# Modulated convolution module and gated convolutional feed-forward block in float32

A Trainium2 kernel in Tile, and a series of changes to it. Each change is traced through the code, then its result is given.

The kernel takes 1024 tokens of width 1024 in two blocks of 512 through a modulated pointwise, 31-tap depthwise and pointwise convolution path, then through a gated feed-forward path of 22 channel pairs. Each product with `w1`, `w2`, `wup` and `wdn` is formed from high and low float32r halves with three TensorE matmuls into PSUM banks, and part of the feed-forward products goes through Strassen-type combinations in `up_both` and `down_strassen`. ScalarE, VectorE and GpSimd split operands and apply the taps and norms, ScalarE and VectorE evacuate PSUM, while the sync queue moves weights and spilled tiles between DRAM and SBUF. Tags such as `A`, `U`, `raw`, `W` and `R` share fixed numbers of slots, and the pools `py`, `pm`, `pn2` and `pu1`, `pat`, `pn` follow one another in the same bytes. Tile derives the semaphores from the reads and writes, and `tc.issue_after` adds a few ordering edges.

## The inputs

The reference program's inputs, by name, type and shape:

~~~text
x: float32 [1, 1024, 1024]
c: float32 [1, 1024]
mod_w: float32 [1, 1024, 6144]
mod_b: float32 [1, 6144]
norm_pre_mix: float32 [1, 1024]
norm_post_mix: float32 [1, 1024]
norm_pre_ffn: float32 [1, 1024]
norm_post_ffn: float32 [1, 1024]
a_pw1_w: float32 [1, 1024, 2048]
a_pw1_b: float32 [1, 2048]
a_dw_w: float32 [1, 31, 1024]
a_dw_b: float32 [1, 1024]
a_ln_g: float32 [1, 1024]
a_ln_b: float32 [1, 1024]
a_pw2_w: float32 [1, 1024, 1024]
a_pw2_b: float32 [1, 1024]
b_group_w: float32 [0, 4, 256, 256]
b_group_b: float32 [0, 1024]
b_scale: float32 [0, 1024]
c_in_w: float32 [0, 1024, 3072]
c_conv_w: float32 [0, 3, 1024]
c_out_w: float32 [0, 1024, 1024]
f_up_w: float32 [1, 1024, 5632]
f_dw_w: float32 [1, 3, 5632]
f_dw_b: float32 [1, 5632]
f_down_w: float32 [1, 2816, 1024]
~~~

## The kernel

This version passes the check below.

~~~python
from contextlib import ExitStack
import concourse.bass as bass
import concourse.tile as tile
from concourse import mybir
from concourse.masks import make_identity
from concourse._compat import with_exitstack
F32 = mybir.dt.float32
F32R = mybir.dt.float32r
AF = mybir.ActivationFunctionType
ALU = mybir.AluOpType
PSUM = bass.MemoryType.PSUM
DRAM = bass.MemoryType.DRAM
P = 128
T = 1024
D = 1024
F = 2816
KD = D // P
NB = 2
TB = T // NB
NT = TB // P
NPAIR = F // P
NSTD = 10
BOTH = range(15, 20)
CHUNKS0 = ((10, 16), (16, 22))
AHEAD = 4
CHUNKS1 = ((0, 8), (8, 16), (16, 22))
CW = 31
EARLY = 2
POOL_TAPS1 = 9
POOL_TAPS = 7
SHARED = 4
PAD = CW - 1
RMS_EPS = 1e-6
LN_EPS = 1e-5
_OFF = {}
_n = 0
for _name, _w in (
    ("c", KD), ("mb_shm", KD), ("mb_scm", KD), ("mb_shf", KD), ("mb_scf", KD), ("pre_mix", KD), ("pre_ffn", KD), ("b1", 2 * KD), ("dww", KD * CW), ("dwb", KD),
    ("lng", KD), ("lnb", KD), ("fw", 2 * NPAIR * 3), ("fb", 2 * NPAIR),
):
    _OFF[_name] = _n
    _n += _w
NV = _n
@with_exitstack
def trunk_kernel(ctx, tc, x, vec, rows, mod_ch, mod_hp, w1, w2, wup, wdn, out):
    nc = tc.nc
    cst = ctx.enter_context(tc.tile_pool(name="cst", bufs=1))
    pa = ctx.enter_context(tc.tile_pool(name="pa", bufs=20))
    pu = ctx.enter_context(tc.tile_pool(name="pu", bufs=11))
    pr = ctx.enter_context(tc.tile_pool(name="pr", bufs=3))
    pw = ctx.enter_context(tc.tile_pool(name="pw", bufs=4))
    sm = ctx.enter_context(tc.tile_pool(name="sm", bufs=4))
    top = ctx.enter_context(ExitStack())
    right = ctx.enter_context(ExitStack())
    py = top.enter_context(tc.tile_pool(name="py", bufs=8))
    pu1 = right.enter_context(tc.tile_pool(name="pu1", bufs=8, side="right"))
    pq = right.enter_context(tc.tile_pool(name="pq", bufs=3, side="right"))
    pg = right.enter_context(tc.tile_pool(name="pg", bufs=1, side="right"))
    ps = ctx.enter_context(tc.tile_pool(name="ps", bufs=6, space=PSUM))
    pc = ctx.enter_context(tc.tile_pool(name="pc", bufs=2, space=PSUM))
    dr = ctx.enter_context(tc.tile_pool(name="dr", bufs=1, space=DRAM))
    uid = [0]
    def nm(s):
        uid[0] += 1
        return f"{s}_{uid[0]}"
    def bank():
        return ps.tile([P, 512], F32, tag="bank", name=nm("bank"))
    def cbank():
        return pc.tile([P, 512], F32, tag="cbank", name=nm("cbank"))
    def tA():
        return pa.tile([P, 2, 512], F32R, tag="A", name=nm("A"))
    def tAf():
        return pa.tile([P, 2, 512], F32, tag="A", name=nm("Af"))
    def tU():
        return pu.tile([P, PAD + 512], F32, tag="U", name=nm("U"))
    def tU1():
        return pu1.tile([P, PAD + 512], F32, tag="U1", name=nm("U1"))
    def tY():
        return py.tile([P, 1024], F32, tag="Y", name=nm("Y"))
    def small(n, tag):
        return sm.tile([P, n], F32, tag=tag, name=nm(tag))
    v = cst.tile([P, NV], F32, name="vecs")
    nc.sync.dma_start(v, vec)
    def V(name, i, n=1):
        o = _OFF[name] + i
        return v[:, o:o + n]
    vec_ = V
    ident = cst.tile([P, P], F32, name="ident")
    make_identity(nc, ident)
    ones = cst.tile([P, P], F32, name="ones")
    nc.gpsimd.memset(ones, 1.0)
    over_d = cst.tile([P, P], F32, name="over_d")
    nc.gpsimd.memset(over_d, 1.0 / D)
    first = cst.tile([P, 32], F32, name="first")
    nc.gpsimd.memset(first, 0.0)
    nc.gpsimd.memset(first[:, 0:1], 1.0)
    mhalf = cst.tile([P, 1], F32, name="mhalf")
    nc.gpsimd.memset(mhalf, -0.5)
    def rsqrt(dst, t, src, scale, eps):
        nc.gpsimd.tensor_scalar(t, src, scale, eps, op0=ALU.mult, op1=ALU.add)
        nc.gpsimd.tensor_tensor(dst, t, mhalf, op=ALU.pow)
    cz = pg.tile([P, KD, 32], F32, name="cz")
    nc.gpsimd.memset(cz, 0.0)
    nc.scalar.activation(cz[:, :, 0], V("c", 0, KD), AF.Silu)
    sh_m = cst.tile([P, KD], F32, name="sh_m")
    s_m = cst.tile([P, KD], F32, name="s_m")
    sh_f = cst.tile([P, KD], F32, name="sh_f")
    s_f = cst.tile([P, KD], F32, name="s_f")
    scb = cst.tile([P, 2, KD], F32, name="scb")
    nc.vector.tensor_scalar(scb[:, 0], V("mb_scm", 0, KD), 1.0, None, op0=ALU.add)
    nc.vector.tensor_scalar(scb[:, 1], V("mb_scf", 0, KD), 1.0, None, op0=ALU.add)
    dma = [None]
    def channel_vectors(k):
        ws = []
        for g in range(2):
            w = tAf().rearrange("p a b -> p (a b)") if k > 1 else tY()
            dma[0] = nc.sync.dma_start(w, mod_ch[k, g])
            ws.append(w)
        return ws
    def channel_partials(ws):
        bk = cbank()
        for g in range(2):
            for q in range(4):
                nc.tensor.matmul(
                    bk[32 * q:32 * q + 32, 0:256], cz[:, 4 * g + q], ws[g][:, 256 * q:256 * (q + 1)],
                    start=g == 0, stop=g == 1)
        part = tU()
        nc.scalar.copy(part[:, 0:256], bk[:, 0:256])
        return bk, part
    def channel_sums(k, bk, part):
        for g in range(2):
            nc.tensor.matmul(bk[:, 256 + g:257 + g], part[:, g * P:(g + 1) * P], ones[:, 0:1], start=True, stop=True)
        nc.vector.tensor_tensor(sh_m[:, k:k + 1], bk[:, 256:257], V("mb_shm", k), op=ALU.add)
        nc.vector.scalar_tensor_tensor(
            s_m[:, k:k + 1], bk[:, 257:258], scb[:, 0, k:k + 1], V("pre_mix", k), op0=ALU.add, op1=ALU.mult)
    def piece_loads(p, h):
        ws = []
        for q in range(4):
            w = tY()
            nc.sync.dma_start(w, mod_hp[p, h, q])
            ws.append(w)
        return ws
    def piece_partials(ws):
        bk = bank()
        for q in range(4):
            for e in range(2):
                kt = 2 * q + e
                g = kt % 4
                nc.tensor.matmul(
                    bk[32 * g:32 * g + 32, :], cz[:, kt], ws[q][:, e * 512:(e + 1) * 512],
                    start=kt < 4, stop=kt >= 4)
        part = tU()
        nc.scalar.copy(part[:, :512], bk)
        return part
    def into_channels(fin):
        def use(part, h):
            b = bank()
            for q in range(4):
                nc.tensor.matmul(b[:, q:q + 1], part[:, q * P:(q + 1) * P], ones[:, 0:1], start=True, stop=True)
            fin(b[:, 0:4], slice(4 * h, 4 * h + 4))
        return use
    def fin_sh(b, ks):
        nc.vector.tensor_tensor(sh_f[:, ks], b, V("mb_shf", 0, KD)[:, ks], op=ALU.add)
    def fin_s(b, ks):
        nc.vector.tensor_tensor(s_f[:, ks], b, scb[:, 1, ks], op=ALU.add)
        nc.vector.tensor_tensor(s_f[:, ks], s_f[:, ks], V("pre_ffn", 0, KD)[:, ks], op=ALU.mult)
    def row_sums(p, row, h, ws, g):
        hs = slice(h * 512, (h + 1) * 512)
        acc = tU()
        nc.gpsimd.memset(acc[:, :512], 0.0)
        nc.sync.dma_start(acc[0:1, :512], rows[row:row + 1, hs])
        for kt in range(KD):
            e = kt % 2
            nc.vector.scalar_tensor_tensor(
                acc[:, :512], ws[kt // 2][:, e * 512:(e + 1) * 512], cz[:, kt, 0:1], acc[:, :512], op0=ALU.mult, op1=ALU.add)
        def use():
            b = bank()
            nc.tensor.matmul(b, ones, acc[:, :512], start=True, stop=True)
            nc.vector.tensor_tensor(g[:, hs], b, g[:, hs], op=ALU.mult)
        return use
    def spread(row, name):
        g = (cst if name == "g_f" else pg).tile([P, D], F32, name=name)
        nc.sync.dma_start(g, rows[row:row + 1, :].to_broadcast([P, D]))
        return g
    def into_rows(row, norm_row, name):
        g = spread(norm_row, name)
        def early(part, h):
            nc.sync.dma_start(part[1:2, :512], rows[row:row + 1, h * 512:(h + 1) * 512])
        def use(part, h):
            hs = slice(h * 512, (h + 1) * 512)
            b = bank()
            nc.tensor.matmul(b, ones, part[:, :512], start=True, stop=True)
            nc.vector.tensor_tensor(g[:, hs], b, g[:, hs], op=ALU.mult)
        return g, early, use
    split_lo = [None]
    split_hi = [None]
    def split(dst, src, hi=nc.scalar, lo=nc.vector):
        if hi is nc.scalar:
            split_hi[0] = nc.scalar.activation(dst[:, 0], src, AF.Copy)
        else:
            hi.tensor_copy(dst[:, 0], src)
        split_lo[0] = lo.tensor_tensor(dst[:, 1], src, dst[:, 0].bitcast(F32), op=ALU.subtract)
    def weights(src, lo=nc.gpsimd):
        raw = pr.tile([P, 1024], F32, tag="raw", name=nm("raw"))
        dma[0] = nc.sync.dma_start(raw, src)
        w = pw.tile([P, 2, 1024], F32R, tag="W", name=nm("W"))
        split(w, raw, lo=lo)
        return w
    def mm3(o, l, r, start, stop):
        nc.tensor.matmul(o, l[0], r[0], start=start, stop=False)
        nc.tensor.matmul(o, l[0], r[1], start=False, stop=False)
        nc.tensor.matmul(o, l[1], r[0], start=False, stop=stop)
    def modulate_T(xs, s, sh, k, hi=nc.vector, lo=nc.vector):
        b = bank()
        for t in range(NT):
            nc.tensor.transpose(b[:, t * P:(t + 1) * P], xs[t][:, k * P:(k + 1) * P], ident)
        hf = tU()
        nc.scalar.activation(hf[:, :512], b, AF.Identity, bias=sh[:, k:k + 1], scale=s[:, k:k + 1])
        if hi is None:
            return hf[:, :512]
        a = tA()
        split(a, hf[:, :512], hi=hi, lo=lo)
        return a
    def load_norm(b):
        xs = []
        for t in range(NT):
            xt = tY()
            nc.sync.dma_start(xt, x[b * TB + t * P:b * TB + (t + 1) * P, :])
            xs.append(xt)
        for xt in xs:
            n = small(4, "n1")
            ss, r = n[:, 0:1], n[:, 2:3]
            junk = tAf()
            nc.scalar.activation(junk.rearrange("p a b -> p (a b)"), xt, AF.Square, accum_out=ss)
            rsqrt(r, n[:, 1:2], ss, 1.0 / D, RMS_EPS)
            nc.vector.tensor_scalar(xt, xt, r, None, op0=ALU.mult)
        return xs
    u = [[None] * KD for _ in range(NB)]
    tail = pg.tile([P, KD, PAD], F32, name="tail")
    def pw1_weights(j, lo=nc.gpsimd):
        return weights(w1[j], lo), weights(w1[KD + j], lo)
    def pw1_step(bks, ws, h, k):
        sl = slice(k * P, (k + 1) * P)
        for o, w in zip(bks, ws):
            mm3(o, (w[:, 0, sl], w[:, 1, sl]), (h[:, 0], h[:, 1]), k == 0, k == KD - 1)
    def glu(b, j, bks):
        ba, bg = bks
        sg = tU()
        nc.scalar.activation(sg[:, :512], bg, AF.Sigmoid, bias=V("b1", KD + j))
        ut = tU() if b == 0 else tU1()
        u[b][j] = ut
        if b == 0:
            nc.gpsimd.memset(ut[:, :PAD], 0.0)
        else:
            nc.scalar.copy(ut[:, :PAD], tail[:, j])
        if b == 0:
            nc.vector.scalar_tensor_tensor(
                ut[:, PAD:PAD + 512], ba, V("b1", j), sg[:, :512], op0=ALU.add, op1=ALU.mult)
        else:
            nc.scalar.activation(ut[:, PAD:PAD + 512], ba, AF.Identity, bias=V("b1", j))
            nc.gpsimd.tensor_tensor(ut[:, PAD:PAD + 512], ut[:, PAD:PAD + 512], sg[:, :512], op=ALU.mult)
        if b == 0:
            nc.scalar.copy(tail[:, j], ut[:, 512:512 + PAD])
    def pw1_half(b, ws, bks, g):
        for k in range(KD):
            pw1_step(bks[g:g + 1], ws[g:g + 1], hT[b][k], k)
    def pw1(b, j, ws=None):
        if ws is None:
            ws = pw1_weights(j)
        bks = [bank(), bank()]
        for g in range(2):
            pw1_half(b, ws, bks, g)
        glu(b, j, bks)
    late = []
    def conv(b, j, on_pool=0):
        ut, acc = u[b][j], cbank()
        k0 = on_pool
        def tap(k):
            return V("dww", j * CW + k)
        nc.scalar.activation(acc, ut[:, k0:k0 + 512], AF.Identity, bias=V("dwb", j), scale=tap(k0))
        def rest():
            acp = None
            for k in range(on_pool):
                q = pq.tile([P, 512], F32, tag="Q", name=nm("Q"))
                nc.scalar.activation(q, ut[:, k:k + 512], AF.Copy, scale=tap(k))
                if acp is None:
                    acp = q
                else:
                    nc.gpsimd.tensor_tensor(acp, acp, q, op=ALU.add)
            for k in range(k0 + 1, CW):
                nc.vector.scalar_tensor_tensor(acc, ut[:, k:k + 512], tap(k), acc, op0=ALU.mult, op1=ALU.add)
            if on_pool:
                nc.vector.tensor_tensor(ut[:, :512], acc, acp, op=ALU.add)
            else:
                nc.scalar.copy(ut[:, :512], acc)
        if b == 0:
            late.append(rest)
        else:
            rest()
        return ut
    def ln_norm(cs, t):
        st = small(12, "bn")
        bs = []
        for h in range(2):
            bk = bank()
            for q in range(4):
                nc.tensor.transpose(bk[:, q * P:(q + 1) * P], cs[4 * h + q][:, t * P:(t + 1) * P], ident)
            nc.vector.bn_stats(st[:, 6 * h:6 * h + 6], bk)
            bs.append(bk)
        n = small(8, "ln")
        mv, r, nmr = n[:, 0:2], n[:, 2:3], n[:, 3:4]
        nc.vector.bn_aggr(mv, st.rearrange("p (a b) -> p a b", b=6))
        rsqrt(r, n[:, 4:5], mv[:, 1:2], 1.0, LN_EPS)
        nc.vector.scalar_tensor_tensor(nmr, mv[:, 0:1], -1.0, r, op0=ALU.mult, op1=ALU.mult)
        z = tY()
        for h in range(2):
            nc.scalar.activation(z[:, h * 512:(h + 1) * 512], bs[h], AF.Identity, bias=nmr, scale=r)
        return z
    def ln_back(zs):
        vs = []
        for k in range(KD):
            bk = bank()
            for t in range(NT):
                nc.tensor.transpose(bk[:, t * P:(t + 1) * P], zs[t][:, k * P:(k + 1) * P], ident)
            vf = tU()
            nc.scalar.activation(vf[:, :512], bk, AF.Silu, bias=V("lnb", k), scale=V("lng", k))
            a = tA()
            split(a, vf[:, :512], hi=nc.vector)
            vs.append(a)
        return vs
    def over_channels(tiles):
        bk = cbank()
        for q in range(KD):
            g = q % 4
            nc.tensor.matmul(bk[32 * g:32 * g + 32, :], first, tiles[q], start=q < 4, stop=q >= 4)
        part = tU()
        nc.vector.tensor_copy(part[:, :512], bk)
        return part
    def ln_center(cs):
        cs = [c[:, :512] for c in cs]
        mu = cbank()
        nc.tensor.matmul(mu, over_d, over_channels(cs)[:, :512], start=True, stop=True)
        sq = []
        for c in cs:
            nc.vector.tensor_tensor(c, c, mu, op=ALU.subtract)
            q = tU()
            if len(sq) % 2 == 0:
                nc.scalar.activation(q[:, :512], c, AF.Square)
            else:
                nc.vector.tensor_tensor(q[:, :512], c, c, op=ALU.mult)
            sq.append(q[:, :512])
        return cs, sq
    def ln_rstd(sq):
        part = over_channels(sq)
        bk = cbank()
        for t in range(NT):
            nc.tensor.matmul(bk[:, t:t + 1], part[:, t * P:(t + 1) * P], over_d[:, 0:1], start=True, stop=True)
        n = small(8, "ln")
        nc.vector.tensor_scalar(n[:, 0:4], bk[:, 0:4], LN_EPS, None, op0=ALU.add)
        nc.gpsimd.tensor_tensor(n[:, 4:8], n[:, 0:4], mhalf.to_broadcast([P, 4]), op=ALU.pow)
        dg = tU()[:, :512].rearrange("p (a b) -> p a b", b=P)
        nc.vector.tensor_tensor(
            dg, ident.unsqueeze(1).to_broadcast([P, NT, P]), n[:, 4:8].unsqueeze(2).to_broadcast([P, NT, P]), op=ALU.mult)
        r = cbank()
        nc.tensor.matmul(r, ones, dg.rearrange("p a b -> p (a b)"), start=True, stop=True)
        return r
    def ln_swish(cs, r):
        vs = []
        for k in range(KD):
            vf = tU()
            nc.vector.tensor_tensor(vf[:, :512], cs[k], r, op=ALU.mult)
            nc.scalar.activation(vf[:, :512], vf[:, :512], AF.Silu, bias=V("lnb", k), scale=V("lng", k))
            a = tA()
            split(a, vf[:, :512], hi=nc.vector)
            vs.append(a)
        return vs
    def pointwise2(b, vs, b2, g_m, x2d):
        xs = [tY() for _ in range(NT)]
        ns = [small(12, "n2") for _ in range(NT)]
        def evacuate(t, h, y):
            hs = slice(h * 512, (h + 1) * 512)
            nc.vector.tensor_tensor(xs[t][:, hs], y, b2[:, hs], op=ALU.add)
            nc.scalar.activation(y, xs[t][:, hs], AF.Square, accum_out=ns[t][:, h:h + 1])
            nc.vector.tensor_tensor(xs[t][:, hs], xs[t][:, hs], g_m[:, hs], op=ALU.mult)
            if h == 0:
                return
            tok = b * TB + t * P
            n = ns[t]
            r, r2 = n[:, 4:5], n[:, 9:10]
            nc.gpsimd.tensor_tensor(n[:, 2:3], n[:, 0:1], n[:, 1:2], op=ALU.add)
            rsqrt(r, n[:, 3:4], n[:, 2:3], 1.0 / D, RMS_EPS)
            x2 = xs[t]
            for i in range(2):
                hs = slice(i * 512, (i + 1) * 512)
                xt = tU()
                nc.sync.dma_start(xt[:, :512], x[tok:tok + P, hs])
                nc.vector.scalar_tensor_tensor(x2[:, hs], x2[:, hs], r, xt[:, :512], op0=ALU.mult, op1=ALU.add)
                nc.scalar.activation(xt[:, :512], x2[:, hs], AF.Square, accum_out=n[:, 5 + i:6 + i])
            nc.sync.dma_start(x2d[tok:tok + P, :], x2)
            nc.gpsimd.tensor_tensor(n[:, 7:8], n[:, 5:6], n[:, 6:7], op=ALU.add)
            rsqrt(r2, n[:, 8:9], n[:, 7:8], 1.0 / D, RMS_EPS)
            nc.vector.tensor_scalar(x2, x2, r2, None, op0=ALU.mult)
        for h in range(2):
            ys = []
            for t in range(NT):
                ys.append(bank())
            ws = []
            for q in range(4):
                ws.append(weights(w2[h, :, 1024 * q:1024 * (q + 1)]))
            def step(t, k, last):
                w = ws[k // 2]
                sl = slice((k % 2) * 512, (k % 2 + 1) * 512)
                a = vs[k]
                ts = slice(t * P, (t + 1) * P)
                mm3(ys[t], (a[:, 0, ts], a[:, 1, ts]), (w[:, 0, sl], w[:, 1, sl]), k == 0, last)
            kk = KD if h == 0 else KD // 2
            for k in range(kk):
                for t in range(NT):
                    step(t, k, k == KD - 1)
            for t in range(NT):
                for k in range(kk, KD):
                    step(t, k, k == KD - 1)
                evacuate(t, h, ys[t])
        return xs
    def modulate_block(xs, s, sh, hi=nc.vector, lo=nc.vector):
        return [modulate_T(xs, s, sh, k, hi, lo) for k in range(KD)]
    halo = cst.tile([P, 2, NPAIR, 2], F32, name="halo")
    hv = cst.tile([P, 2, NPAIR, 2], F32, name="hv")
    def up_pair(b, jj, h2, lo_eng=nc.gpsimd, bank=bank, whole=True):
        cv = []
        ws = [weights(wup[g * NPAIR + jj], lo_eng) for g in range(2)]
        bks = [bank(), bank()]
        for g in range(2):
            for k in range(KD):
                sl = slice(k * P, (k + 1) * P)
                mm3(bks[g], (ws[g][:, 0, sl], ws[g][:, 1, sl]), (h2[k][:, 0], h2[k][:, 1]), k == 0, k == KD - 1)
        for g in range(2):
            i = g * NPAIR + jj
            bk = bks[g]
            o = _OFF["fw"] + i
            wk = [v[:, o + q * 2 * NPAIR:o + q * 2 * NPAIR + 1] for q in range(3)]
            t = tU()
            nc.scalar.activation(t[:, :512], bk, AF.Identity, bias=V("fb", i), scale=wk[2])
            nc.vector.scalar_tensor_tensor(t[:, 1:512], bk[:, 0:511], wk[1], t[:, 1:512], op0=ALU.mult, op1=ALU.add)
            nc.vector.scalar_tensor_tensor(t[:, 2:512], bk[:, 0:510], wk[0], t[:, 2:512], op0=ALU.mult, op1=ALU.add)
            if b + 1 < NB:
                nc.scalar.copy(halo[:, g, jj, :], bk[:, 510:512])
            if b > 0:
                nc.gpsimd.tensor_tensor(t[:, 0:2], t[:, 0:2], hv[:, g, jj, :], op=ALU.add)
            cv.append(t)
        s = tU()
        nc.scalar.activation(s[:, :512], cv[0][:, :512], AF.Silu)
        nc.vector.tensor_tensor(s[:, :512], s[:, :512], cv[1][:, :512], op=ALU.mult)
        if not whole:
            return s[:, :512]
        a = tA()
        split(a, s[:, :512])
        return a
    def halo_terms(lo, hi):
        n = hi - lo
        for g in range(2):
            o = _OFF["fw"] + g * NPAIR + lo
            w0 = v[:, o:o + n]
            w1_ = v[:, o + 2 * NPAIR:o + 2 * NPAIR + n]
            h0, h1 = halo[:, g, lo:hi, 0], halo[:, g, lo:hi, 1]
            d0, d1 = hv[:, g, lo:hi, 0], hv[:, g, lo:hi, 1]
            t = sm.tile([P, NPAIR], F32, tag="ht", name=nm("ht"), bufs=2)
            nc.gpsimd.tensor_tensor(t[:, :n], w0, h0, op=ALU.mult)
            nc.gpsimd.tensor_tensor(d0, w1_, h1, op=ALU.mult)
            nc.gpsimd.tensor_tensor(d0, d0, t[:, :n], op=ALU.add)
            nc.gpsimd.tensor_tensor(d1, w0, h1, op=ALU.mult)
    def down_spill(lo, hi, h, hid, lo_eng, yd):
        n = hi - lo
        ys = [bank() for _ in range(NT)]
        for q in range(n // 2):
            ww = weights(wdn[h, :, (lo // 2 + q) * 1024:(lo // 2 + q + 1) * 1024], lo_eng)
            for t in range(NT):
                ts = slice(t * P, (t + 1) * P)
                for e in range(2):
                    kk = 2 * q + e
                    a = hid[kk]
                    sl = slice(e * 512, (e + 1) * 512)
                    mm3(ys[t], (a[:, 0, ts], a[:, 1, ts]), (ww[:, 0, sl], ww[:, 1, sl]), kk == 0, kk == n - 1)
                if q == n // 2 - 1:
                    y = tU()[:, :512]
                    nc.scalar.copy(y, ys[t])
                    nc.sync.dma_start(yd[t * P:(t + 1) * P, h * 512:(h + 1) * 512], y)
    def hid_pair(sa, sb, a11, odd):
        T1, T2 = slice(0, 256), slice(256, 512)
        c = slice(256, 512) if odd else T1
        nc.scalar.activation(a11[:, 0, c], sa[:, T1], AF.Copy)
        nc.vector.tensor_tensor(a11[:, 1, c], sa[:, T1], a11[:, 0, c].bitcast(F32), op=ALU.subtract)
        a2 = tA()
        split(a2, sb)
        f = [tU()[:, :512] for _ in range(2)]
        G = nc.gpsimd
        G.tensor_tensor(f[0][:, T1], sa[:, T2], sb[:, T2], op=ALU.add)
        G.tensor_tensor(f[1][:, T1], sa[:, T1], sa[:, T2], op=ALU.subtract)
        G.tensor_tensor(f[0][:, T2], f[0][:, T1], sa[:, T1], op=ALU.subtract)
        G.tensor_tensor(f[1][:, T2], sb[:, T1], f[0][:, T2], op=ALU.subtract)
        ss = [tA(), tA()]
        for a, x in zip(ss, f):
            split(a, x, lo=G)
        def at(a, o):
            return lambda t: (a[:, 0, o + t * P:o + (t + 1) * P], a[:, 1, o + t * P:o + (t + 1) * P])
        return {
            "A11": at(a11, 256 if odd else 0), "A12": at(a2, 0), "A22": at(a2, 256),
            "S1": at(ss[0], 0), "S2": at(ss[0], 256), "S3": at(ss[1], 0), "S4": at(ss[1], 256)}
    def mm3g(o, l, r, start, stop, group):
        nc.tensor.matmul(o, l[0], r[0], start=start, stop=False, skip_group_check=group)
        nc.tensor.matmul(o, l[0], r[1], start=False, stop=False, skip_group_check=group)
        nc.tensor.matmul(o, l[1], r[0], start=False, stop=stop, skip_group_check=group)
    def both_operands(h2, xs, keep):
        V, G = nc.vector, nc.gpsimd
        spare = [pat.tile([P, 2, 512], F32R, tag="AT", name=nm("AT")) for _ in range(8)]
        def operand(x, lo, held=False):
            a = spare.pop() if spare and not held else tA()
            split(a, x, lo=lo)
            return a
        B = {"B11": h2[:4], "B21": h2[4:], "B22": [], "B1": [], "B2": [], "B3": [], "B4": []}
        for k in range(4):
            h11, h21 = h2[k].bitcast(F32), h2[k + 4].bitcast(F32)
            x12 = modulate_T(xs, s_f, sh_f, k, hi=None)
            nc.sync.dma_start(keep[k], x12)
            x22 = modulate_T(xs, s_f, sh_f, k + 4, hi=None)
            B["B22"].append(operand(x22, V, True))
            t1, t2, t3, t4 = [tU()[:, :512] for _ in range(4)]
            V.tensor_tensor(t1, x12, h11[:, 0], op=ALU.subtract)
            V.tensor_tensor(t1, t1, h11[:, 1], op=ALU.subtract)
            G.tensor_tensor(t3, x22, x12, op=ALU.subtract)
            V.tensor_tensor(t2, x22, t1, op=ALU.subtract)
            G.tensor_tensor(t4, h21[:, 0], t2, op=ALU.subtract)
            G.tensor_tensor(t4, t4, h21[:, 1], op=ALU.add)
            for n, x, lo in (("B1", t1, V), ("B2", t2, V), ("B3", t3, V), ("B4", t4, G)):
                B[n].append(operand(x, lo))
        return B
    def up_both(jj, B, hd):
        V, G = nc.vector, nc.gpsimd
        L, H = slice(0, 512), slice(512, 1024)
        raw = []
        for g in range(2):
            r = pr.tile([P, 1024], F32, tag="raw", name=nm("raw"))
            nc.sync.dma_start(r, wup[g * NPAIR + jj])
            raw.append(r)
        rg, rv = raw
        def operand(src, lo):
            n = src.shape[1]
            W = pw.tile([P, 2, 1024], F32R, tag="W", name=nm("W"))
            split(W[:, :, :n], src, lo=lo)
            return lambda o: lambda k: (W[:, 0, o + k * P:o + (k + 1) * P], W[:, 1, o + k * P:o + (k + 1) * P])
        w1_ = operand(rg, V)
        r12 = pr.tile([P, 1024], F32, tag="raw", name=nm("raw"))
        G.tensor_tensor(r12[:, L], rv[:, L], rv[:, H], op=ALU.add)
        G.tensor_tensor(r12[:, H], r12[:, L], rg[:, L], op=ALU.subtract)
        w2_ = operand(r12, V)
        G.tensor_tensor(rv[:, L], rg[:, L], rv[:, L], op=ALU.subtract)
        w3_ = operand(rv, G)
        G.tensor_tensor(rg[:, H], rg[:, H], r12[:, H], op=ALU.subtract)
        w4_ = operand(rg[:, H], V)
        ug, uv = [pm.tile([P, 1024], F32, tag=t, name=nm(t)) for t in ("ug", "uv")]
        X, Z, Q = bank(), bank(), bank()
        def product(o, w, Bs, start, group):
            for k in range(4):
                mm3g(o, w(k), (Bs[k][:, 0], Bs[k][:, 1]), start and k == 0, k == 3, group)
        def add(y, o):
            V.tensor_tensor(y, o, y, op=ALU.add)
        product(X, w1_(0), B["B11"], True, True)
        nc.scalar.copy(ug[:, L], X)
        product(Z, w1_(512), B["B21"], True, False)
        add(ug[:, L], Z)
        product(X, w2_(512), B["B2"], False, True)
        nc.scalar.copy(uv[:, L], X)
        product(Q, w3_(0), B["B3"], True, True)
        nc.scalar.copy(uv[:, H], Q)
        product(X, w2_(0), B["B1"], False, True)
        add(uv[:, H], X)
        product(Q, w3_(512), B["B4"], False, True)
        add(uv[:, L], Q)
        product(X, w4_(0), B["B22"], False, True)
        nc.scalar.copy(ug[:, H], X)
        cv = []
        for g, u_ in ((1, uv), (0, ug)):
            i = g * NPAIR + jj
            o = _OFF["fw"] + i
            wk = [v[:, o + q * 2 * NPAIR:o + q * 2 * NPAIR + 1] for q in range(3)]
            t = pm.tile([P, 1024], F32, tag="tv" if g else "tg", name=nm("t"))
            nc.scalar.activation(t, u_, AF.Identity, bias=vec_("fb", i), scale=wk[2])
            V.scalar_tensor_tensor(t[:, 1:], u_[:, :1023], wk[1], t[:, 1:], op0=ALU.mult, op1=ALU.add)
            V.scalar_tensor_tensor(t[:, 2:], u_[:, :1022], wk[0], t[:, 2:], op0=ALU.mult, op1=ALU.add)
            cv.append(t)
        nc.scalar.activation(cv[1], cv[1], AF.Silu)
        G.tensor_tensor(cv[1], cv[1], cv[0], op=ALU.mult)
        nc.sync.dma_start(hd, cv[1])
    def down_raw(lo, n):
        raws = []
        for p in range(0, n // 2, 2):
            w = min(2, n // 2 - p)
            r = {}
            for f in range(2):
                for h in range(2):
                    k = lo + f * (n // 2) + p
                    t = pn.tile([P, 1024], F32, tag="R", name=nm("R"))
                    nc.sync.dma_start(t[:, :w * 512], wdn[h, :, k * 512:(k + w) * 512])
                    r[f, h] = t[:, :w * 512]
            raws.append((p, w, r))
        return raws
    def down_strassen(new, lo, n, ops, raws, yacc, ns=None, done=None):
        last = done is not None
        D1, D2 = slice(0, 512), slice(512, 1024)
        X, Z, Q = [[bank() for _ in range(2)] for _ in range(3)]
        def accumulate(o, t, ds, first):
            y = yacc[t][:, ds]
            if first and new:
                nc.scalar.copy(y, o)
            else:
                nc.vector.tensor_tensor(y, o, y, op=ALU.add)
        def final(t, h, junk):
            if last:
                hs = slice(h * 512, (h + 1) * 512)
                nc.scalar.activation(junk, yacc[t][:, hs], AF.Square, accum_out=ns[t][:, h:h + 1])
                nc.vector.tensor_tensor(yacc[t][:, hs], yacc[t][:, hs], g_f[:, hs], op=ALU.mult)
        def operand(src, w, lo_eng):
            W = pw.tile([P, 2, 1024], F32R, tag="W", name=nm("W"))
            split(W[:, :, :w * 512], src, lo=lo_eng)
            return W
        V, G = nc.vector, nc.gpsimd
        def sweep(name, src, banks, start, group, lo_eng, by_token=False):
            ws = []
            for i, (p, w, r) in enumerate(raws):
                W = operand(src(i), w, lo_eng)
                ws.append((p, w, W))
                if by_token:
                    continue
                for e in range(w):
                    for t in range(2):
                        mm3g(banks[t], ops[p + e][name](t), (W[:, 0, e * 512:(e + 1) * 512], W[:, 1, e * 512:(e + 1) * 512]),
                             start and p + e == 0, p + e == n // 2 - 1, group)
            if by_token:
                for t in range(2):
                    for p, w, W in ws:
                        for e in range(w):
                            mm3g(banks[t], ops[p + e][name](t), (W[:, 0, e * 512:(e + 1) * 512], W[:, 1, e * 512:(e + 1) * 512]),
                                 start and p + e == 0, p + e == n // 2 - 1, group)
                    by_token(t)
        def combine(out, a, b):
            V.tensor_tensor(out, a, b, op=ALU.subtract)
        sweep("A11", lambda i: raws[i][2][0, 0], X, True, True, V)
        for t in range(2):
            accumulate(X[t], t, D1, True)
        sweep("A12", lambda i: raws[i][2][1, 0], Z, True, False, G)
        for p, w, r in raws:
            combine(r[0, 0], r[0, 1], r[0, 0])
            t = pn2.tile([P, 1024], F32, tag="R2", name=nm("R2"))[:, :w * 512]
            combine(t, r[1, 1], r[0, 0])
            r["B2"] = t
        for t in range(2):
            accumulate(Z[t], t, D1, False)
            final(t, 0, Z[t])
        sweep("S2", lambda i: raws[i][2]["B2"], X, False, True, V)
        for t in range(2):
            accumulate(X[t], t + 2, D1, True)
        for p, w, r in raws:
            combine(r[0, 1], r[1, 1], r[0, 1])
        sweep("S3", lambda i: raws[i][2][0, 1], Q, True, True, V)
        for t in range(2):
            accumulate(Q[t], t + 2, D2, True)
        for p, w, r in raws:
            combine(r[1, 0], r[1, 0], r["B2"])
        sweep("S1", lambda i: raws[i][2][0, 0], X, False, True, G)
        for t in range(2):
            accumulate(X[t], t + 2, D2, False)
            final(t + 2, 1, tU()[:, :512])
        def end(banks, dt, ds, h):
            def f(t):
                accumulate(banks[t], t + dt, ds, dt == 0)
                final(t + dt, h, banks[t])
                if last:
                    done(t + dt)
            return f
        sweep("A22", lambda i: raws[i][2][1, 0], Q, False, True, V, end(Q, 2, D1, 0))
        sweep("S4", lambda i: raws[i][2][1, 1], X, False, True, V if last else G, end(X, 0, D2, 1))
    def finish(b, yacc, ns, x2d):
        def done(t):
            tok = b * TB + t * P
            x2 = [tU()[:, :512] for h in range(2)]
            n = ns[t]
            r = n[:, 4:5]
            for h in range(2):
                nc.sync.dma_start(x2[h], x2d[tok:tok + P, h * 512:(h + 1) * 512])
            nc.gpsimd.tensor_scalar(n[:, 2:3], n[:, 0:1], 1.0 / D, RMS_EPS, op0=ALU.mult, op1=ALU.add)
            rsqrt(r, n[:, 3:4], n[:, 1:2], 1.0 / D, n[:, 2:3])
            for h in range(2):
                hs = slice(h * 512, (h + 1) * 512)
                y = yacc[t][:, hs]
                if h == 0 and t + 2 < NT:
                    nc.scalar.mul(y, y, r)
                    nc.gpsimd.tensor_tensor(y, y, x2[h], op=ALU.add)
                else:
                    nc.vector.scalar_tensor_tensor(y, y, r, x2[h], op0=ALU.mult, op1=ALU.add)
                nc.sync.dma_start(out[tok:tok + P, hs], y)
        return done
    G, DV = nc.gpsimd, nc.vector
    hT = [[None] * KD for _ in range(NB)]
    xs = load_norm(0)
    ws = pw1_weights(0, DV)
    chunk = [channel_vectors(k) for k in range(KD)]
    issue = ctx.enter_context(ExitStack())
    issue.enter_context(tc.issue_after(dma[0].ins))
    bks = [bank(), bank()]
    part = [channel_partials(chunk[0])]
    for k in range(KD + 1):
        if k + 1 < KD:
            part.append(channel_partials(chunk[k + 1]))
        if k < KD:
            channel_sums(k, *part[k])
            hT[0][k] = modulate_T(xs, s_m, sh_m, k)
        if k > 0:
            pw1_step(bks, ws, hT[0][k - 1], k - 1)
    glu(0, 0, bks)
    cs0 = [conv(0, 0, POOL_TAPS)]
    loaded, parts = [], []
    def pieces():
        if parts:
            p, h, part = parts.pop(0)
            into[p][1](part, h)
        if loaded:
            p, h, w = loaded.pop(0)
            part = piece_partials(w)
            if into[p][0]:
                into[p][0](part, h)
            parts.append((p, h, part))
        if todo:
            p, h = todo.pop(0)
            loaded.append((p, h, piece_loads(p, h)))
    for j in range(1, KD):
        ws = pw1_weights(j)
        pw1(0, j, ws)
        if j == 2:
            with tc.issue_after(dma[0].ins):
                b2, g_f = spread(2, "b2"), spread(4, "g_f")
                g_m, early_m, use_m = into_rows(0, 3, "g_m")
            into = [(early_m, use_m), (None, into_channels(fin_sh)), (None, into_channels(fin_s))]
            todo = [(p, h) for p in range(3) for h in range(2)]
        if j == 1:
            xs = load_norm(1)
        if j == 2:
            hT[1] = modulate_block(xs, s_m, sh_m, nc.scalar, G)
        if j >= KD - 2:
            pieces()
        cs0.append(conv(0, j, POOL_TAPS))
        if j >= SHARED:
            pw1(1, j, ws)
            if j >= KD - 2:
                pieces()
    for j in range(SHARED - 2):
        pw1(1, j)
        pieces()
    for f in late:
        f()
    x2d = dr.tile([T, D], F32, name="x2d")
    zs = [ln_norm(cs0, t) for t in range(2)]
    j = SHARED - 2
    ws, bks = pw1_weights(j), [bank(), bank()]
    pw1_half(1, ws, bks, 0)
    zs += [ln_norm(cs0, t) for t in range(2, NT)]
    pw1_half(1, ws, bks, 1)
    glu(1, j, bks)
    pieces()
    vs = ln_back(zs)
    while todo or loaded or parts:
        pieces()
    issue.close()
    xs = pointwise2(0, vs, b2, g_m, x2d)
    pw1(1, SHARED - 1)
    h2 = modulate_block(xs, s_f, sh_f)
    after = split_lo[0]
    yd = dr.tile([TB, D], F32, name="yd")
    hd = {}
    def spill(b, jj, h2, *how):
        x = up_pair(b, jj, h2, *how, whole=False)
        hd[b, jj] = dr.tile([P, 512], F32, name=f"hd_{b}_{jj}")
        nc.sync.dma_start(hd[b, jj], x)
    hid, gf = [], []
    for jj in range(NSTD):
        hid.append(up_pair(0, jj, h2))
        if jj in (6, 8):
            h = jj // 2 - 3
            gf.append(row_sums(3, 1, h, piece_loads(3, h), g_f))
    for h in range(2):
        down_spill(0, NSTD, h, hid, G, yd)
    cs1 = [conv(1, j, POOL_TAPS1) for j in range(EARLY)]
    with tc.issue_after(after.ins):
        cs1 += [conv(1, j, POOL_TAPS1) for j in range(EARLY, KD)]
    cm, sq = ln_center(cs1)
    r = ln_rstd(sq)
    vs = ln_swish(cm, r)
    for jj in range(NSTD, NSTD + 2):
        spill(0, jj, h2)
    xs = pointwise2(1, vs, b2, g_m, x2d)
    right.close()
    pat = right.enter_context(tc.tile_pool(name="pat", bufs=8, side="right", reuse_waits="tile"))
    keep = [dr.tile([P, 512], F32, name=f"keep_{k}") for k in range(4)]
    B = both_operands(h2, xs, keep)
    for f in gf:
        f()
    for jj in range(NSTD + 2, BOTH[0]):
        spill(0, jj, h2)
    halo_terms(0, BOTH[0])
    top.close()
    pm = top.enter_context(tc.tile_pool(name="pm", bufs=2, reuse_waits="tile"))
    for jj in BOTH:
        d = dr.tile([P, 1024], F32, name=f"hd_{jj}")
        up_both(jj, B, d)
        for b in range(2):
            hd[b, jj] = d[:, b * 512:(b + 1) * 512]
    right.close()
    pn = right.enter_context(tc.tile_pool(name="pn", bufs=8, side="right", reuse_waits="tile"))
    def reload(src):
        x = tU()[:, :512]
        nc.sync.dma_start(x, src)
        return x
    h2b = []
    for k in range(4):
        a = tA()
        split(a, reload(keep[k]))
        h2b.append(a)
    h2b += B["B22"]
    for jj in range(BOTH[-1] + 1, NPAIR):
        spill(0, jj, h2)
    halo_terms(BOTH[-1] + 1, NPAIR)
    top.close()
    pn2 = top.enter_context(tc.tile_pool(name="pn2", bufs=3, reuse_waits="tile"))
    def whole_down(b, chunks, tile_of, new):
        yacc = [pn2.tile([P, 1024], F32, tag="yacc", name=nm("yacc"), bufs=NT) for _ in range(NT)]
        if not new:
            for t in range(NT):
                nc.sync.dma_start(yacc[t], yd[t * P:(t + 1) * P, :])
        for ci, (lo, hi) in enumerate(chunks):
            n = hi - lo
            ops, a11, raws = [], None, None
            for p in range(n // 2):
                if p == max(0, n // 2 - 2):
                    raws = down_raw(lo, n)
                sa, sb = tile_of(lo + p), tile_of(lo + n // 2 + p)
                if p % 2 == 0:
                    a11 = tA()
                ops.append(hid_pair(sa, sb, a11, p % 2))
            ready = split_hi[0]
            last = ci == len(chunks) - 1
            ns = [small(8, "n3") for _ in range(NT)] if last else None
            down_strassen(new and ci == 0, lo, n, ops, raws, yacc, ns, finish(b, yacc, ns, x2d) if last else None)
        return ready
    ready = whole_down(0, CHUNKS0, lambda jj: reload(hd[0, jj]), False)
    for jj in range(AHEAD):
        spill(1, jj, h2b, DV, cbank)
    with tc.issue_after(ready.ins):
        whole_down(1, CHUNKS1, lambda jj: reload(hd[1, jj]) if (1, jj) in hd else up_pair(1, jj, h2b, DV, whole=False), True)
def _layout(i):
    import numpy as np
    def f(name):
        return np.asarray(i[name])
    def ch(a):
        a = np.asarray(a)
        n = a.shape[-1] // P
        a = a.reshape(-1, n, P)
        return a.transpose(2, 0, 1).reshape(P, -1)
    dww = f("a_dw_w")[0]
    dww = dww.reshape(CW, KD, P).transpose(2, 1, 0).reshape(P, KD * CW)
    mb = f("mod_b")[0].reshape(6, D)
    vec = np.concatenate([
        ch(f("c")), ch(mb[0]), ch(mb[1]), ch(mb[3]), ch(mb[4]), ch(f("norm_pre_mix")), ch(f("norm_pre_ffn")), ch(f("a_pw1_b")), dww, ch(f("a_dw_b")),
        ch(f("a_ln_g")), ch(f("a_ln_b")), ch(f("f_dw_w")[0]), ch(f("f_dw_b")),
    ], axis=1)
    rows = np.stack([
        mb[2], mb[5], f("a_pw2_b")[0], f("norm_post_mix")[0], f("norm_post_ffn")[0]])
    mw = f("mod_w")[0].reshape(KD, P, 6, D)
    mch = mw[:, :, 0:2].reshape(2, 4, P, 2, KD, P).transpose(4, 0, 2, 1, 3, 5).reshape(KD, 2, P, 1024)
    mhp = mw[:, :, 2:6].reshape(4, 2, P, 4, 2, 512).transpose(3, 4, 0, 2, 1, 5).reshape(4, 2, 4, P, 1024)
    def cols(w):
        k, n = w.shape
        return w.reshape(k // P, P, n // P, P).transpose(2, 1, 0, 3).reshape(n // P, P, k)
    def halves(w):
        k = w.shape[0]
        return w.reshape(k // P, P, 2, 512).transpose(2, 1, 0, 3).reshape(2, P, k // P * 512)
    return {
        "x": f("x")[0], "vec": vec, "rows": rows, "mod_ch": mch, "mod_hp": mhp, "w1": cols(f("a_pw1_w")[0]),
        "w2": halves(f("a_pw2_w")[0]), "wup": cols(f("f_up_w")[0]), "wdn": halves(f("f_down_w")[0]),
    }
def kernel(**inputs):
    import numpy as np
    import concourse.bacc as bacc
    from concourse.bass_utils import run_bass_kernel_spmd
    nc = bacc.Bacc("TRN2", target_bir_lowering=False, num_devices=1, dynamic_dma_scratch_size=1024)
    arrays, args = {}, []
    for name, a in _layout(inputs).items():
        a = np.ascontiguousarray(a)
        arrays[f"in_{name}"] = a
        args.append(nc.dram_tensor(f"in_{name}", a.shape, mybir.dt.from_np(a.dtype), kind="ExternalInput").ap())
    o = nc.dram_tensor("out_0", (T, D), F32, kind="ExternalOutput").ap()
    with tile.TileContext(nc, schedule_with_timeline_sim=True) as tc:
        trunk_kernel(tc, *args, o)
    r = run_bass_kernel_spmd(nc, [arrays], core_ids=[0])
    return r.results[0]["out_0"].reshape(1, T, D)
~~~

## The check

Each version is built for the chip and then run in the instruction-level simulator with its race detector on. The run must end, and the outputs must be finite and agree with the reference within bounds. A version can fail by a data race (a PSUM bank conflict among them), a semaphore race, a deadlock, NaN or inf, wrong values, a read of memory that it has not written, or a refusal by the build. The simulator fills memory that was never written with NaN and refuses most reads of bytes that still belong to an earlier tile. Tile gives a tile its slot at its first write; tiles of one tag take their slots in the order in which the code first writes them, while other ready work may be reordered; a deadlock over slots is found when the kernel is built.

## Change 1, to the kernel above

~~~diff
--- before.py
+++ after.py
@@ -20,12 +20,10 @@
 NT = TB // P
 NPAIR = F // P
 NSTD = 10
-BOTH = range(15, 20)
-CHUNKS0 = ((10, 16), (16, 22))
-AHEAD = 4
+NSEP = 14
+CHUNKS0 = ((10, 18), (18, 22))
 CHUNKS1 = ((0, 8), (8, 16), (16, 22))
 CW = 31
-EARLY = 2
 POOL_TAPS1 = 9
 POOL_TAPS = 7
 SHARED = 4
@@ -426,7 +424,7 @@
         return [modulate_T(xs, s, sh, k, hi, lo) for k in range(KD)]
     halo = cst.tile([P, 2, NPAIR, 2], F32, name="halo")
     hv = cst.tile([P, 2, NPAIR, 2], F32, name="hv")
-    def up_pair(b, jj, h2, lo_eng=nc.gpsimd, bank=bank, whole=True):
+    def up_pair(b, jj, h2, lo_eng=nc.gpsimd, whole=True):
         cv = []
         ws = [weights(wup[g * NPAIR + jj], lo_eng) for g in range(2)]
         bks = [bank(), bank()]
@@ -776,10 +774,10 @@
     after = split_lo[0]
     yd = dr.tile([TB, D], F32, name="yd")
     hd = {}
-    def spill(b, jj, h2, *how):
-        x = up_pair(b, jj, h2, *how, whole=False)
-        hd[b, jj] = dr.tile([P, 512], F32, name=f"hd_{b}_{jj}")
-        nc.sync.dma_start(hd[b, jj], x)
+    def spill(jj):
+        x = up_pair(0, jj, h2, whole=False)
+        hd[0, jj] = dr.tile([P, 512], F32, name=f"hd_{jj}")
+        nc.sync.dma_start(hd[0, jj], x)
     hid, gf = [], []
     for jj in range(NSTD):
         hid.append(up_pair(0, jj, h2))
@@ -788,48 +786,34 @@
             gf.append(row_sums(3, 1, h, piece_loads(3, h), g_f))
     for h in range(2):
         down_spill(0, NSTD, h, hid, G, yd)
-    cs1 = [conv(1, j, POOL_TAPS1) for j in range(EARLY)]
     with tc.issue_after(after.ins):
-        cs1 += [conv(1, j, POOL_TAPS1) for j in range(EARLY, KD)]
+        cs1 = [conv(1, j, POOL_TAPS1) for j in range(KD)]
+    for f in gf:
+        f()
+    spill(NSTD)
     cm, sq = ln_center(cs1)
+    spill(NSTD + 1)
     r = ln_rstd(sq)
     vs = ln_swish(cm, r)
-    for jj in range(NSTD, NSTD + 2):
-        spill(0, jj, h2)
     xs = pointwise2(1, vs, b2, g_m, x2d)
     right.close()
     pat = right.enter_context(tc.tile_pool(name="pat", bufs=8, side="right", reuse_waits="tile"))
     keep = [dr.tile([P, 512], F32, name=f"keep_{k}") for k in range(4)]
     B = both_operands(h2, xs, keep)
-    for f in gf:
-        f()
-    for jj in range(NSTD + 2, BOTH[0]):
-        spill(0, jj, h2)
-    halo_terms(0, BOTH[0])
+    for jj in range(NSTD + 2, NSEP):
+        spill(jj)
+    halo_terms(0, NSEP)
     top.close()
     pm = top.enter_context(tc.tile_pool(name="pm", bufs=2, reuse_waits="tile"))
-    for jj in BOTH:
+    for jj in range(NSEP, NPAIR):
         d = dr.tile([P, 1024], F32, name=f"hd_{jj}")
         up_both(jj, B, d)
         for b in range(2):
             hd[b, jj] = d[:, b * 512:(b + 1) * 512]
+    top.close()
     right.close()
-    pn = right.enter_context(tc.tile_pool(name="pn", bufs=8, side="right", reuse_waits="tile"))
-    def reload(src):
-        x = tU()[:, :512]
-        nc.sync.dma_start(x, src)
-        return x
-    h2b = []
-    for k in range(4):
-        a = tA()
-        split(a, reload(keep[k]))
-        h2b.append(a)
-    h2b += B["B22"]
-    for jj in range(BOTH[-1] + 1, NPAIR):
-        spill(0, jj, h2)
-    halo_terms(BOTH[-1] + 1, NPAIR)
-    top.close()
-    pn2 = top.enter_context(tc.tile_pool(name="pn2", bufs=3, reuse_waits="tile"))
+    pn = top.enter_context(tc.tile_pool(name="pn", bufs=8, reuse_waits="tile"))
+    pn2 = right.enter_context(tc.tile_pool(name="pn2", bufs=3, side="right", reuse_waits="tile"))
     def whole_down(b, chunks, tile_of, new):
         yacc = [pn2.tile([P, 1024], F32, tag="yacc", name=nm("yacc"), bufs=NT) for _ in range(NT)]
         if not new:
@@ -850,11 +834,18 @@
             ns = [small(8, "n3") for _ in range(NT)] if last else None
             down_strassen(new and ci == 0, lo, n, ops, raws, yacc, ns, finish(b, yacc, ns, x2d) if last else None)
         return ready
-    ready = whole_down(0, CHUNKS0, lambda jj: reload(hd[0, jj]), False)
-    for jj in range(AHEAD):
-        spill(1, jj, h2b, DV, cbank)
-    with tc.issue_after(ready.ins):
-        whole_down(1, CHUNKS1, lambda jj: reload(hd[1, jj]) if (1, jj) in hd else up_pair(1, jj, h2b, DV, whole=False), True)
+    def reload(src):
+        x = tU()[:, :512]
+        nc.sync.dma_start(x, src)
+        return x
+    whole_down(0, CHUNKS0, lambda jj: reload(hd[0, jj]), False)
+    h2 = []
+    for k in range(4):
+        a = tA()
+        split(a, reload(keep[k]))
+        h2.append(a)
+    h2 += B["B22"]
+    whole_down(1, CHUNKS1, lambda jj: up_pair(1, jj, h2, DV, whole=False) if jj < NSEP else reload(hd[1, jj]), True)
 def _layout(i):
     import numpy as np
     def f(name):
~~~

The change sends pairs 14 to 21 through `up_both`, drops the ahead-of-time block-1 spills, moves `spill` calls around `ln_center`, and swaps the sides of `pn` and `pn2`. Two things are to be checked: whether the 11 `U` slots hold `sq` together with the tiles of `spill(NSTD + 1)`, and whether the 20 `A` slots let `whole_down(1, ...)` progress with eight `h2` tiles held.

`ln_center` leaves eight `q` tiles of tag `U` in `sq`; its `part` is already consumed by the `mu` matmul they depend on. `spill(NSTD + 1)` writes two `t` tiles and one `s`, and 8 + 3 = 11. The loop `for f in gf:` now stands before `spill(NSTD)`, so the two `acc` tiles of `row_sums` are read and free by then. The spilled pair needs nothing from `ln_rstd`, so it completes, and `part` and `dg` of `ln_rstd` take the slots it frees.

In `whole_down(1, ...)` four rebuilt tiles and four `B22` tiles, held in `pa`, leave 12 slots. Chunk (0, 8) writes two `a11`, four `a2` and eight `ss` tiles, 14 in all. Both `a11` tiles are complete before the last two `ss` tiles, because `hid_pair` fills the odd half before `a2`. Of these tiles sweep `A11` reads only `a11`, so it runs and releases both: 8 + 14 - 2 = 20. `pat` holds only `B1` to `B4` tiles, last read in `up_both`, so `pn2` can take its place.

Verdict: it passes the check.

Result: the version passed the check.

## Change 2, to the kernel above

~~~diff
--- before.py
+++ after.py
@@ -45,7 +45,7 @@
 def trunk_kernel(ctx, tc, x, vec, rows, mod_ch, mod_hp, w1, w2, wup, wdn, out):
     nc = tc.nc
     cst = ctx.enter_context(tc.tile_pool(name="cst", bufs=1))
-    pa = ctx.enter_context(tc.tile_pool(name="pa", bufs=20))
+    pa = ctx.enter_context(tc.tile_pool(name="pa", bufs=21))
     pu = ctx.enter_context(tc.tile_pool(name="pu", bufs=11))
     pr = ctx.enter_context(tc.tile_pool(name="pr", bufs=3))
     pw = ctx.enter_context(tc.tile_pool(name="pw", bufs=4))
~~~

Pool `pa` gets 21 buffers for tag `A` instead of 20. Two things are to be checked: whether `pa`, the other left-side pools and the right-side pools open with them fit together in an SBUF partition, and whether the `A` tiles, first written in code order, obtain slots without a circular wait in `both_operands` and `whole_down`.

An `A` tile is `[P, 2, 512]` in F32R or F32, 4 KiB per partition, so `pa` takes 86,016 bytes. Without padding, `cst` adds 8,740, `pu` 23,848, `pr` 12,288, `pw` 32,768, `sm` 880 and `py` 32,768. On the right `pu1` takes 17,344 and `pq` 6,144, which brings the sum to 220,796. `pg` needs 10,176: `cz` 1,024, `tail` 960, `b2` and `g_m` 4,096 each.

The Trainium skill, page "SBUF — State Buffer", gives 224 KiB per partition, 229,376 bytes, with the DMA scratch taken out of it; here that is `dynamic_dma_scratch_size=1024`. No more than 7,556 bytes remain for `pg`. It is the last SBUF pool opened at the start, and none of the others closes before the first `right.close()`.

For the slots, `both_operands` needs 8 `h2` tiles and 12 operands, 20. In `whole_down` block 1 holds 8 tiles and a chunk of 14, two of which the `A11` sweep frees, again 20. One more slot makes no circular wait. The build has no room for `pg` and refuses the kernel.

Verdict: the build refuses it.

Result: the version was refused by the build.

~~~text
ValueError: Not enough space for pool "pg" with 9.9375 kb per partition, max_allocated=0 in MemoryType.SB. There was 6.84375 kb per partition left
  Pool allocated at kernel.py:58
  line 901, in kernel: trunk_kernel(tc, *args, o)
~~~

## Change 3, to the kernel above

~~~diff
--- before.py
+++ after.py
@@ -45,7 +45,7 @@
 def trunk_kernel(ctx, tc, x, vec, rows, mod_ch, mod_hp, w1, w2, wup, wdn, out):
     nc = tc.nc
     cst = ctx.enter_context(tc.tile_pool(name="cst", bufs=1))
-    pa = ctx.enter_context(tc.tile_pool(name="pa", bufs=20))
+    pa = ctx.enter_context(tc.tile_pool(name="pa", bufs=21))
     pu = ctx.enter_context(tc.tile_pool(name="pu", bufs=11))
     pr = ctx.enter_context(tc.tile_pool(name="pr", bufs=3))
     pw = ctx.enter_context(tc.tile_pool(name="pw", bufs=4))
@@ -236,7 +236,7 @@
             nc.vector.tensor_scalar(xt, xt, r, None, op0=ALU.mult)
         return xs
     u = [[None] * KD for _ in range(NB)]
-    tail = pg.tile([P, KD, PAD], F32, name="tail")
+    tail = cst.tile([P, KD, PAD], F32, name="tail")
     def pw1_weights(j, lo=nc.gpsimd):
         return weights(w1[j], lo), weights(w1[KD + j], lo)
     def pw1_step(bks, ws, h, k):
~~~

Pool `pa` grows from 20 to 21 buffers, and `tail` is allocated from `cst` instead of `pg`. Two things are to be checked: whether all pools open at once while `py`, `pu1`, `pq` and `pg` live fit in an SBUF partition, and whether `tail` holds the columns written by `glu(0, j, ...)` until `glu(1, j, ...)` reads them.

`tail` is `[P, KD, PAD]` in F32, 960 bytes, and both `cst` and `pg` are open while `py`, `pu1` and `pq` live. Moving it makes `cst` 9,700 bytes and `pg` 9,216 and leaves their sum alone. `pa` grows by one 4 KiB slot to 86,016. With `pu` 23,848, `pr` 12,288, `pw` 32,768, `sm` 880, `py` 32,768, `pu1` 17,344 and `pq` 6,144, the pools opened before `pg` take 221,756 bytes without padding.

The Trainium skill, page "SBUF — State Buffer", puts a partition at 224 KiB, 229,376 bytes, less the DMA scratch, here 1,024. That leaves no more than 6,596 for the 9,216 of `pg`, the last SBUF pool to be opened at the start.

At the second place, `glu(0, j, ...)` writes `tail[:, j]` and `glu(1, j, ...)` reads the same `tail[:, j]`. Each `j` has its own 30 columns, the tile is allocated once, and `cst` stays open to the end, so the columns are kept. The new home of `tail` is harmless, but `pg` does not fit and the build refuses it.

Verdict: the build refuses it.

Result: the version was refused by the build.

~~~text
ValueError: Not enough space for pool "pg" with 9 kb per partition, max_allocated=0 in MemoryType.SB. There was 5.90625 kb per partition left
  Pool allocated at kernel.py:58
  line 901, in kernel: trunk_kernel(tc, *args, o)
~~~

## Change 4, to the kernel above

~~~diff
--- before.py
+++ after.py
@@ -850,11 +850,19 @@
             ns = [small(8, "n3") for _ in range(NT)] if last else None
             down_strassen(new and ci == 0, lo, n, ops, raws, yacc, ns, finish(b, yacc, ns, x2d) if last else None)
         return ready
+    def reload(src):
+        x = tU()[:, :512]
+        nc.sync.dma_start(x, src)
+        return x
     ready = whole_down(0, CHUNKS0, lambda jj: reload(hd[0, jj]), False)
-    for jj in range(AHEAD):
-        spill(1, jj, h2b, DV, cbank)
     with tc.issue_after(ready.ins):
-        whole_down(1, CHUNKS1, lambda jj: reload(hd[1, jj]) if (1, jj) in hd else up_pair(1, jj, h2b, DV, whole=False), True)
+        h2 = []
+        for k in range(4):
+            a = tA()
+            split(a, reload(keep[k]))
+            h2.append(a)
+        h2 += B["B22"]
+        whole_down(1, CHUNKS1, lambda jj: up_pair(1, jj, h2, DV, whole=False) if jj not in BOTH else reload(hd[1, jj]), True)
 def _layout(i):
     import numpy as np
     def f(name):
~~~

The ahead-of-time `spill(1, ...)` calls are removed, `h2` is rebuilt from `keep` and `B22` after `whole_down(0, ...)`, and block 1 computes every pair outside `BOTH` with `up_pair`. Two things are to be checked: whether the 20 `A` slots suffice for eight `h2` tiles plus each chunk's `hid_pair` operands, and whether `hv` is written for every pair outside `BOTH`.

The four `h2b` tiles are still split from `keep`, but nothing reads them any more, so their slots are free after the split. In `whole_down(0, ...)` four `B22` tiles and a chunk's 11 operands make 15, and the second chunk takes slots as the first one's sweeps release them. `ready` is a `split` of that call and needs nothing of block 1, so the edges of `tc.issue_after` run one way.

Block 1 holds four rebuilt tiles and four `B22`, which leaves 12 slots. Chunk (0, 8) writes two `a11`, four `a2` and eight `ss` tiles, 14. Both `a11` tiles are full before the last two `ss` tiles; of these tiles sweep `A11` reads only `a11`, so it runs and frees both, and 8 + 14 - 2 = 20.

`halo_terms(0, BOTH[0])` writes `hv` for pairs 0 to 14, and the later call writes it for 20 and 21. `up_pair(0, ...)` filled `halo` for exactly these in the `hid` loop and in `spill`. `jj not in BOTH` selects the same 17 pairs, and pairs 15 to 19 reload `hd[1, jj]`, stored by `up_both`.

Verdict: it passes the check.

Result: the version passed the check.

## Change 5, on top of change 1

~~~diff
--- before.py
+++ after.py
@@ -20,11 +20,11 @@
 NT = TB // P
 NPAIR = F // P
 NSTD = 10
-NSEP = 14
+BOTH = range(13, 20)
 CHUNKS0 = ((10, 18), (18, 22))
 CHUNKS1 = ((0, 8), (8, 16), (16, 22))
 CW = 31
-POOL_TAPS1 = 9
+POOL_TAPS1 = 11
 POOL_TAPS = 7
 SHARED = 4
 PAD = CW - 1
@@ -424,7 +424,7 @@
         return [modulate_T(xs, s, sh, k, hi, lo) for k in range(KD)]
     halo = cst.tile([P, 2, NPAIR, 2], F32, name="halo")
     hv = cst.tile([P, 2, NPAIR, 2], F32, name="hv")
-    def up_pair(b, jj, h2, lo_eng=nc.gpsimd, whole=True):
+    def up_pair(b, jj, h2, lo_eng=nc.gpsimd, bank=bank, whole=True):
         cv = []
         ws = [weights(wup[g * NPAIR + jj], lo_eng) for g in range(2)]
         bks = [bank(), bank()]
@@ -800,20 +800,22 @@
     pat = right.enter_context(tc.tile_pool(name="pat", bufs=8, side="right", reuse_waits="tile"))
     keep = [dr.tile([P, 512], F32, name=f"keep_{k}") for k in range(4)]
     B = both_operands(h2, xs, keep)
-    for jj in range(NSTD + 2, NSEP):
-        spill(jj)
-    halo_terms(0, NSEP)
+    spill(NSTD + 2)
+    halo_terms(0, BOTH[0])
     top.close()
     pm = top.enter_context(tc.tile_pool(name="pm", bufs=2, reuse_waits="tile"))
-    for jj in range(NSEP, NPAIR):
+    for jj in BOTH:
         d = dr.tile([P, 1024], F32, name=f"hd_{jj}")
         up_both(jj, B, d)
         for b in range(2):
             hd[b, jj] = d[:, b * 512:(b + 1) * 512]
+    right.close()
+    pn = right.enter_context(tc.tile_pool(name="pn", bufs=8, side="right", reuse_waits="tile"))
+    for jj in range(BOTH[-1] + 1, NPAIR):
+        spill(jj)
+    halo_terms(BOTH[-1] + 1, NPAIR)
     top.close()
-    right.close()
-    pn = top.enter_context(tc.tile_pool(name="pn", bufs=8, reuse_waits="tile"))
-    pn2 = right.enter_context(tc.tile_pool(name="pn2", bufs=3, side="right", reuse_waits="tile"))
+    pn2 = top.enter_context(tc.tile_pool(name="pn2", bufs=3, reuse_waits="tile"))
     def whole_down(b, chunks, tile_of, new):
         yacc = [pn2.tile([P, 1024], F32, tag="yacc", name=nm("yacc"), bufs=NT) for _ in range(NT)]
         if not new:
@@ -838,14 +840,15 @@
         x = tU()[:, :512]
         nc.sync.dma_start(x, src)
         return x
-    whole_down(0, CHUNKS0, lambda jj: reload(hd[0, jj]), False)
-    h2 = []
-    for k in range(4):
-        a = tA()
-        split(a, reload(keep[k]))
-        h2.append(a)
-    h2 += B["B22"]
-    whole_down(1, CHUNKS1, lambda jj: up_pair(1, jj, h2, DV, whole=False) if jj < NSEP else reload(hd[1, jj]), True)
+    ready = whole_down(0, CHUNKS0, lambda jj: reload(hd[0, jj]), False)
+    with tc.issue_after(ready.ins):
+        h2 = []
+        for k in range(4):
+            a = tA()
+            split(a, reload(keep[k]))
+            h2.append(a)
+        h2 += B["B22"]
+        whole_down(1, CHUNKS1, lambda jj: up_pair(1, jj, h2, DV, whole=False) if jj not in BOTH else reload(hd[1, jj]), True)
 def _layout(i):
     import numpy as np
     def f(name):
~~~

The change routes pairs 13 to 19 through `up_both`, spills 20 and 21 afterwards, raises `POOL_TAPS1` to 11, rearranges `pn` and `pn2`, and puts block 1 under `tc.issue_after(ready.ins)`. Two things are to be checked: whether `h2` and `B["B22"]` keep their bytes past `right.close()` for their later readers, and whether `hd` and `hv` are written for every pair that reads them.

The block-0 `h2` tiles come from `tA()` in `modulate_T`, and `B22` passes `True` for `held`, so all 12 lie in `pa`, which no `close()` touches. `pat` holds only `B1` to `B4` tiles, read last in `up_both` for pair 19, so `pn` may follow in its bytes. `spill(20)` and `spill(21)` read `h2` before the name is bound to the new list. In block 1, eight held tiles and a chunk of 14, less the two `a11` tiles that sweep `A11` frees early, fill 20 slots. `ready` belongs to `whole_down(0, ...)` and needs nothing of block 1.

`hd[0, jj]` is stored by `spill` for 10, 11, 12, 20 and 21 and by `up_both` for 13 to 19, which covers `CHUNKS0`. `hv` is written for 0 to 12 and for 20 and 21; `jj not in BOTH` names exactly these, and 13 to 19 reload `hd[1, jj]`. With `POOL_TAPS1 = 11`, taps 0 to 10 go through `Q`, tap 11 starts `acc` and 12 to 30 follow on VectorE: 31 taps.

Verdict: it passes the check.

Result: the version passed the check.
